# A change to a kernel

A Trainium2 kernel in Tile. Each change is traced through the code before it is run; then its result is given, and at the end why.

## The inputs

From the reference program:

~~~python
D_MODEL = 1024
BATCH = 1
SEQ = 256
DEPTH = 1
HEAD_DIM = 64
NSA_HEADS = 8
NSA_KV_GROUPS = 2
NSA_REP = NSA_HEADS // NSA_KV_GROUPS
CMP_BLOCK = 32
CMP_STRIDE = 16
CMP_HIDDEN = 128
SLC_BLOCK = 64
SLC_TOP = 16
NSA_WINDOW = 512
NSA_QBLOCK = 64
FORCE_SCORE = 1.0e4
DIL_CONFIGS = ((128, 1), (512, 4), (2048, 16))
DIL_GROUPS = 3
DIL_HEADS_PER_GROUP = 4
DIL_HEADS = DIL_GROUPS * DIL_HEADS_PER_GROUP
DIL_QBLOCK = 128
D_FF = 2816
CONV_WIDTH = 3
RMS_EPS = 1e-6
NEG_INF = -1e30
D_IN = (NSA_HEADS * HEAD_DIM + 6 * NSA_KV_GROUPS * HEAD_DIM + 3 * NSA_HEADS
        + 3 * DIL_HEADS * HEAD_DIM + 2 * D_MODEL)
kernel_name = "hybrid_nsa_dilated_gated_merge"
_drawn_inputs = setup_inputs
def setup_inputs(seed: int = 0) -> dict:
    key = jax.random.key(seed)
    ks = jax.random.split(key, 20)
    f = jnp.float32
    dh = HEAD_DIM
    def nrm(k, shape, scale):
        return jax.random.normal(k, shape, f) * scale
    return {
        "x": jax.random.normal(ks[0], (BATCH, SEQ, D_MODEL), f),
        "g_mix": 1.0 + nrm(ks[1], (DEPTH, D_MODEL), 0.01),
        "w_in": nrm(ks[2], (DEPTH, D_MODEL, D_IN), D_MODEL ** -0.5),
        "pe_cmp_k": nrm(ks[3], (DEPTH, CMP_BLOCK, dh), 0.1),
        "w_cmp_k1": nrm(ks[4], (DEPTH, CMP_BLOCK * dh, CMP_HIDDEN), (CMP_BLOCK * dh) ** -0.5),
        "w_cmp_k2": nrm(ks[5], (DEPTH, CMP_HIDDEN, dh), CMP_HIDDEN ** -0.5),
        "pe_cmp_v": nrm(ks[6], (DEPTH, CMP_BLOCK, dh), 0.1),
        "w_cmp_v1": nrm(ks[7], (DEPTH, CMP_BLOCK * dh, CMP_HIDDEN), (CMP_BLOCK * dh) ** -0.5),
        "w_cmp_v2": nrm(ks[8], (DEPTH, CMP_HIDDEN, dh), CMP_HIDDEN ** -0.5),
        "w_proj_nsa": nrm(ks[9], (DEPTH, NSA_HEADS * dh, D_MODEL), (NSA_HEADS * dh) ** -0.5),
        "w_proj_dil": nrm(ks[10], (DEPTH, DIL_HEADS_PER_GROUP * dh, D_MODEL), (DIL_HEADS_PER_GROUP * dh) ** -0.5),
        "w_out": nrm(ks[11], (DEPTH, D_MODEL, D_MODEL), D_MODEL ** -0.5),
        "g_ffn": 1.0 + nrm(ks[12], (DEPTH, D_MODEL), 0.01),
        "w_up": nrm(ks[13], (DEPTH, D_MODEL, 2 * D_FF), D_MODEL ** -0.5),
        "conv_w": nrm(ks[14], (DEPTH, CONV_WIDTH, D_FF), CONV_WIDTH ** -0.5),
        "conv_b": nrm(ks[15], (DEPTH, D_FF), 0.01),
        "w_down": nrm(ks[16], (DEPTH, D_FF, D_MODEL), D_FF ** -0.5),
        "g_final": 1.0 + nrm(ks[17], (D_MODEL,), 0.01),
    }
def setup_inputs(seed=0):
    import zlib
    import numpy as np
    out = dict(_drawn_inputs(seed))
    spreads = {}
    factors = {'g_mix': 8.0,
     'pe_cmp_k': 8.0,
     'pe_cmp_v': 9.743,
     'g_ffn': 30.866,
     'conv_b': 41.613,
     'g_final': 33.064}
    for name, (base, spread) in spreads.items():
        noise = np.random.default_rng([zlib.crc32(name.encode()), seed]).standard_normal(out[name].shape)
        drawn = base * np.exp(spread * noise) if base else spread * noise
        out[name] = __import__('jax').numpy.asarray(drawn.astype(out[name].dtype))
    for name, factor in factors.items():
        out[name] = (out[name] * factor).astype(out[name].dtype)
    return out
~~~

## The kernel

This version passes the check below. Parts that the changes do not touch are left out, as marked.

~~~python
from contextlib import ExitStack
import numpy as np
import concourse.bass as bass
import concourse.bacc as bacc
import concourse.masks as masks
import concourse.tile as tile
from concourse import mybir
from concourse.bass_utils import run_bass_kernel_spmd
F32 = mybir.dt.float32
F32R = mybir.dt.float32r
I32 = mybir.dt.int32
AF = mybir.ActivationFunctionType
OP = mybir.AluOpType
PSUM = bass.MemoryType.PSUM
S = 256
# ... lines 16 to 26 left out
SLOPE_B = [float(s) for s in (2.0 ** (-8.0 * np.arange(1, 13) / 12)).astype(np.float32)]
DIL = [((0, 0), (2, 0)), ((1, 0), (0, 1)), ((2, 1), (1, 1)), ((0, 2), (2, 2)), ((1, 2), (0, 3)), ((2, 3), (1, 3))]
INS = ["x", "g_mix", "w_in", "pe_cmp_k", "w_cmp_k1", "w_cmp_k2", "pe_cmp_v", "w_cmp_v1", "w_cmp_v2",
       "w_proj_nsa", "w_proj_dil", "w_out", "g_ffn", "w_up", "conv_w", "conv_b", "w_down", "g_final"]
def blocks(w):
# ... lines 32 to 39 left out
    for c in (1304, 2072):
        cols = [(c + (4 * g + s) * 64, c + (4 * g + s) * 64 + 64) for pair in DIL for g, s in pair]
# ... lines 42 to 46 left out
    for j in range(NF + LAG):
        if j < NF:
            b += [kc(wu, (c, c + 256)) for c in (j * 256, DFF + j * 256)]
        if j >= LAG:
            b.append(kc(wd[(j - LAG) * 256:(j - LAG + 1) * 256], (0, D)))
    return [m.reshape(128, -1) for m in b]
def small(w):
    def t(v):
        return v.reshape(-1, 128).T
    return np.concatenate([t(w["g_mix"]), t(w["g_ffn"]), t(w["conv_b"]), t(w["conv_w"]), t(w["pe_cmp_k"]),
                           t(w["pe_cmp_v"]), w["w_cmp_k2"][0], w["w_cmp_v2"][0]], axis=1)
class Unit:
    def __init__(self, n, mm, evac=None, split=None, pre=None):
        self.n, self.mm, self.evac, self.split, self.pre = n, mm, evac, split, pre
        self.raw = self.hi = self.lo = None
def build(ctx, tc, a, out):
    nc = tc.nc
    V, A, P, T = nc.vector, nc.scalar, nc.gpsimd, nc.tensor
    const = ctx.enter_context(tc.tile_pool(name="const", bufs=1))
    wraw = ctx.enter_context(tc.tile_pool(name="wraw", bufs=3))
    wsp = ctx.enter_context(tc.tile_pool(name="wsp", bufs=3))
    ps = ctx.enter_context(tc.tile_pool(name="ps", bufs=2, space=PSUM))
    ctx.enter_context(tc.manual_schedule())
    def pd(shape, tag="d"):
        return ps.tile([128] + shape, F32, name="ps_" + tag, tag=tag, bufs=1 if tag == "s" else 2)
    xT = const.tile([128, 8, S], F32, name="xT")
    sm_ = const.tile([128, 264], F32, name="small")
    ident = const.tile([128, 128], F32, name="ident")
    masks.make_identity(nc, ident)
# ... lines 76 to 84 left out
    def split_hi(u, c0=0, c1=None):
        c1 = c1 or u.n
        A.activation(u.hi[:, c0:c1], u.raw[:, c0:c1], AF.Copy)
# ... lines 88 to 110 left out
    def parts(groups, w_stationary=True, start=True, stop=True):
        banks = set()
        for (bank, po, ks) in groups:
            for (wh, wl, xh, xl) in ks:
                for x in (xh, xl):
                    l, r = (wh, x) if w_stationary else (x, wh)
                    T.matmul(po, l, r, start=start and bank not in banks, stop=False, skip_group_check=True)
                    banks.add(bank)
        for (bank, po, ks) in groups:
            for n, (wh, wl, xh, xl) in enumerate(ks):
                l, r = (wl, xh) if w_stationary else (xh, wl)
                T.matmul(po, l, r, start=False, stop=stop and n == len(ks) - 1, skip_group_check=True)
# ... lines 123 to 126 left out
    hTh = const.tile([128, 8, S], F32R, name="hTh")
    hTl = const.tile([128, 8, S], F32R, name="hTl")
# ... lines 129 to 132 left out
    def split_x(kt, g):
        A.activation(hTh[:, kt], xT[:, kt], AF.Copy, scale=g[:, kt:kt + 1])
        V.scalar_tensor_tensor(hTl[:, kt], xT[:, kt], g[:, kt:kt + 1], hTh.bitcast(F32)[:, kt],
                               op0=OP.mult, op1=OP.subtract)
    def mean_sq(acc, tag):
        p = pd([2], tag)
        for t in range(2):
            T.matmul(p[:, t:t + 1], acc[:, t * 128:(t + 1) * 128], inv_d, start=True, stop=True)
        return p
    def rstd_of(p, name):
        rs = const.tile([128, 2], F32, name=name)
        A.activation(rs, p, AF.Identity, bias=epsc)
        P.tensor_tensor(out=rs, in0=rs, in1=nhalf, op=OP.pow)
        return rs
    def rows_of(rs, name, tag):
        p = pd([S], tag)
        for t in range(2):
            T.matmul(p[:, t * 128:(t + 1) * 128], rs[:, t:t + 1].to_broadcast([128, 128]), ident,
                     start=True, stop=True)
        R = const.tile([128, S], F32, name=name)
        A.activation(R, p, AF.Copy)
# ... lines 154 to 156 left out
    st = ExitStack()
    att = st.enter_context(tc.tile_pool(name="att", bufs=1))
    qa = att.tile([128, 4, S], F32, name="qa")
    Vn = att.tile([128, 2, 280], F32, name="Vn")
    qb = att.tile([128, 6, S], F32, name="qb")
    kb = att.tile([128, 6, S], F32, name="kb")
    vb = att.tile([128, 2, 3, 256], F32, name="vb")
    QS = att.tile([128, 8, S], F32R, name="QS")
    KH = att.tile([128, 2, 2, S], F32R, name="KH")
    KL = att.tile([128, 2, S], F32R, name="KL")
    XC = att.tile([128, 4, 520], F32R, name="XC", tag="MB")
    gates = att.tile([128, 2, 24], F32, name="gates")
    oah = att.tile([128, 4, S], F32R, name="oah")
    oal = att.tile([128, 4, S], F32R, name="oal")
    obh = att.tile([128, 2, S], F32R, name="obh")
    obl = att.tile([128, 2, S], F32R, name="obl")
    rt = {}
    def mmT(u, tiles, k, xh, xl, tag="d"):
        p = pd([len(tiles), S], tag)
        wh, wl = w3(u, k)
        parts([(0, p[:, i], [(wh[:, kt, c * 128:c * 128 + 128], wl[:, kt, c * 128:c * 128 + 128], xh[:, kt], xl[:, kt])
                             for kt in range(k)]) for i, c in enumerate(tiles)])
# ... lines 179 to 181 left out
    def mm_chunks(chunks, hooks=()):
        def f(u):
            hk = dict(hooks)
            u.p = pd([2, S])
            wh, wl = w3(u, 8)
            k0 = 0
            for n in chunks:
                for q, (l, r) in enumerate(((wh, hTh), (wl, hTh), (wh, hTl))):
                    for i in range(2):
                        for kt in range(k0, k0 + n):
                            T.matmul(u.p[:, i], l[:, kt, i * 128:i * 128 + 128], r[:, kt],
                                     start=kt == 0 and i == 0 and q == 0, stop=kt == 7 and q == 2,
                                     skip_group_check=True)
# ... lines 195 to 198 left out
    def mm_nat(u, n):
        wh, wl = w3(u, 8)
        if 2 * n <= 512:
            p = pd([2, n])
            u.p = [p[:, 0], p[:, 1]]
        else:
            p = pd([2, 512], "s")
# ... lines 206 to 210 left out
    def ev_cmp(u):
        R = rt["R"]
        t = att.tile([128, 2, 2, 128], F32, name="E", tag="E", bufs=2)
        f = att.tile([128, 4, 256], F32, name="PT", tag="PT", bufs=2)
        for i in range(2):
            p = u.p[:, i].rearrange("p (s two) -> p two s", two=2)
            Rv = R.rearrange("p (s two) -> p two s", two=2)
            for g in range(2):
                for par in range(2):
                    V.tensor_tensor(out=t[par * 64:par * 64 + 64, i, g, :], in0=p[g * 64:g * 64 + 64, par],
                                    in1=Rv[g * 64:g * 64 + 64, par], op=OP.mult)
            for hf in range(2):
                P.tensor_tensor(out=f[:, 2 * i + hf].rearrange("p (c m) -> p c m", m=8),
                                in0=t[:, i].rearrange("p g (c m) -> p (g c) m", m=8),
                                in1=peT[:, None, i * 16 + hf * 8:i * 16 + hf * 8 + 8].to_broadcast([128, 32, 8]),
                                op=OP.add)
        xr["f"] = f
    def split_cmp(i):
        f = xr["f"][:, 2 * i:2 * i + 2]
        hi, lo = XC[:, 2 * i:2 * i + 2, 0:256], XC[:, 2 * i:2 * i + 2, 256:512]
        A.activation(hi, f, AF.Copy)
        P.tensor_sub(lo, f, XC.bitcast(F32)[:, 2 * i:2 * i + 2, 0:256])
    def mm_first(u):
        split_tiles(units[2])
        split_range(units[2], 0, 1120)
        ps_ = [pd([2, S]) for _ in range(2)]
        k0 = 0
        for n in CHUNKS:
            for v in range(2):
# ... lines 240 to 242 left out
                for q, (l, r) in enumerate(((wh, hTh), (wl, hTh), (wh, hTl))):
                    for i in range(2):
                        for kt in range(k0, k0 + n):
                            T.matmul(u.p[:, i], l[:, kt, i * 128:i * 128 + 128], r[:, kt],
                                     start=kt == 0 and i == 0 and q == 0, stop=kt == 7 and q == 2,
                                     skip_group_check=True)
# ... lines 249 to 252 left out
    units.append(Unit(2048, mm_first, ev_cmp))
    def ev_k(dst, lo, n=2, scale=None):
        def f(u):
            if scale is None:
                V.tensor_tensor(out=dst[:, lo:lo + n], in0=u.p, in1=bc(rt["R"], n), op=OP.mult)
            else:
                V.scalar_tensor_tensor(dst[:, lo:lo + n], u.p, scale, bc(rt["R"], n), op0=OP.mult, op1=OP.mult)
# ... lines 260 to 263 left out
    def ev_ka(u):
        k = att.tile([128, 2, S], F32, name="E", tag="E", bufs=2)
        V.tensor_tensor(out=k, in0=u.p, in1=bc(rt["R"], 2), op=OP.mult)
        for g in range(2):
            h = slice(g * 64, g * 64 + 64)
            o = slice(64 - g * 64, 128 - g * 64)
            A.activation(KH[h, g], k[h], AF.Copy)
            V.tensor_sub(KL[h], k[h], KH.bitcast(F32)[h, g])
            A.activation(KH[o, g], k[h], AF.Copy)
    units.append(Unit(2048, lambda u: None, ev_ka))
# ... lines 274 to 277 left out
    def w1_hi(u):
        for i in range(2):
            d, _, r = w1_parts(u, i)
            A.activation(d[:, :, 0], r, AF.Copy)
# ... lines 282 to 285 left out
    def mm_w1(i):
        def f(u):
            if i == 0:
                rt["ph"] = pd([2, 2, 128])
            p = rt["ph"]
            for m in range(16):
# ... lines 292 to 294 left out
                T.matmul(p[0:64, i].rearrange("p h c -> p (h c)"), x, w[:, m % 8], start=m == 0, stop=m == 15,
                         skip_group_check=True)
        return f
    def ev_v(u):
        for t in range(2):
            A.activation(Vn[:, t, :], u.p[t], AF.Copy, scale=rt["rs"][:, t:t + 1])
    def gates_of():
        A.activation(gates, Vn[:, :, 256:280], AF.Exp, scale=-1.0)
        V.tensor_scalar(gates, gates, 1.0, None, op0=OP.add)
        V.reciprocal(gates, gates)
    units.append(Unit(2240, lambda u: mm_nat(u, 280), ev_v))
    def q_parts(i):
        for g in range(2):
            h = slice(g * 64, g * 64 + 64)
            o = slice(64 - g * 64, 128 - g * 64)
            q = slice(g * 4 + 2 * i, g * 4 + 2 * i + 2)
            A.activation(QS[h, q], qa[h, 2 * i:2 * i + 2], AF.Copy)
            V.tensor_sub(QS[o, q], qa[h, 2 * i:2 * i + 2], QS.bitcast(F32)[h, q])
    units.append(Unit(2048, mm_plain, ev_k(qa, 0, scale=-0.125)))
    units.append(Unit(2048, mm_w1(0), split=(w1_hi, w1_lo)))
    units.append(Unit(2048, mm_plain, ev_k(qa, 2, scale=-0.125)))
    units.append(Unit(2048, mm_w1(1), split=(w1_hi, w1_lo)))
    for i in range(3):
        units.append(Unit(2048, mm_plain, ev_k(qb, 2 * i, scale=-0.125)))
    for i in range(3):
        units.append(Unit(2048, mm_plain, ev_k(kb, 2 * i)))
    def ev_vb(i):
        def f(u):
            for t in range(2):
                A.activation(vb[:, t, i, :], u.p[t], AF.Copy, scale=rt["rs"][:, t:t + 1])
        return f
    for i in range(3):
        units.append(Unit(2048, lambda u: mm_nat(u, 256), ev_vb(i)))
    ML = {}
    def ev_ml(i):
        def f(u):
            ab = i // 4
            if i % 4 == 0:
                ML[ab] = att.tile([128, 8, S], F32, name="ML%d" % ab, tag="MA" if ab == 0 else "MB")
            ev_k(ML[ab], 2 * (i % 4))(u)
        return f
    for i in range(8):
        units.append(Unit(2048, mm_plain, ev_ml(i)))
    mixh, mixl = [], []
    def mix_out(i, h):
        if h == 0:
            mixh.append(att.tile([128, 4, S], F32R, name="mixh", tag="E", bufs=2))
            mixl.append(att.tile([128, 4, S], F32R, name="mixl", tag="PT", bufs=2))
        hs = slice(4 * i + 2 * h, 4 * i + 2 * h + 2)
        ho = slice(2 * h, 2 * h + 2)
        m = ML[0][:, hs]
        V.tensor_tensor(out=m, in0=m, in1=ML[1][:, hs], op=OP.add)
        A.activation(mixh[i][:, ho], m, AF.Copy)
        V.tensor_sub(mixl[i][:, ho], m, mixh[i].bitcast(F32)[:, ho])
    def mm_pd(u):
        for h in range(4):
            p = mmT(u, [2 * h, 2 * h + 1], 2, obh, obl, "do"[h % 2])
            mB = ML[1][:, 2 * h:2 * h + 2]
            V.tensor_tensor(out=mB, in0=p, in1=mB, op=OP.mult)
            if h % 2:
                mix_out(0, h // 2)
    def mm_pn(i):
        def f(u):
            for h in range(2):
                p = mmT(u, [2 * h, 2 * h + 1], 4, oah, oal)
                m = ML[0][:, 4 * i + 2 * h:4 * i + 2 * h + 2]
                V.tensor_tensor(out=m, in0=p, in1=m, op=OP.mult)
# ... lines 362 to 364 left out
    units.append(Unit(2048, mm_pn(0)))
    units.append(Unit(2048, mm_pd))
    units.append(Unit(2048, mm_pn(1)))
    def mm_out(u):
        u.p = pd([2, S], "o")
        wh, wl = w3(u, 8)
        for k in range(4):
            for q, (l, r) in enumerate(((wh, mixh), (wl, mixh), (wh, mixl))):
                for i in range(2):
                    for kt in (2 * k, 2 * k + 1):
                        T.matmul(u.p[:, i], l[:, kt, i * 128:i * 128 + 128], r[kt // 4][:, kt % 4],
                                 start=kt == 0 and i == 0 and q == 0, stop=k == 3 and q == 2, skip_group_check=True)
    def ev_out(c):
        def f(u):
            x = xT[:, 2 * c:2 * c + 2]
            V.tensor_tensor(out=x, in0=x, in1=u.p, op=OP.add)
            for k in range(2):
                split_x(2 * c + k, G2)
            if c == 0:
                rt["sqs"] = att.tile([128, 4, 2, S], F32, name="sqs", tag="MA")
            sq = rt["sqs"][:, c]
            P.tensor_tensor(out=sq, in0=x, in1=x, op=OP.mult)
            if c:
                P.tensor_tensor(out=sq, in0=sq, in1=rt["sq"], op=OP.add)
            rt["sq"] = sq
            if c == 3:
                rt["acc2"] = const.tile([128, S], F32, name="acc2")
                P.tensor_tensor(out=rt["acc2"], in0=sq[:, 0], in1=sq[:, 1], op=OP.add)
        return f
    for c in range(4):
        units.append(Unit(2048, mm_out, ev_out(c)))
    ffn = {}
    def ev_u(j):
        def f(u):
            f_ = ffn["pool"]
            U = f_.tile([128, 2, S + 2], F32, name="U", tag="U", bufs=2)
            V.memset(U[:, :, 0:2], 0.0)
            V.tensor_tensor(out=U[:, :, 2:], in0=u.p, in1=bc(rt["R2"], 2), op=OP.mult)
            C = f_.tile([128, 2, S], F32, name="C", tag="C", bufs=2)
            for c in range(2):
                t = 2 * j + c
                A.activation(C[:, c], U[:, c, 2:], AF.Identity, scale=CW(2, t), bias=CB[:, t:t + 1])
            for w in (1, 0):
                for c in range(2):
                    t = 2 * j + c
                    V.scalar_tensor_tensor(C[:, c], U[:, c, w:w + S], CW(w, t), C[:, c], op0=OP.mult, op1=OP.add)
            ffn["C", j] = C
        return f
    def pre_g(j):
        def f(u):
            C = ffn["C", j]
            A.activation(C, C, AF.Gelu_apprx_tanh)
            V.tensor_tensor(out=C, in0=C, in1=bc(rt["R2"], 2), op=OP.mult)
        return f
    def ev_g(j):
        def f(u):
            f_ = ffn["pool"]
            M = f_.tile([128, 2, S], F32, name="M", tag="M", bufs=2)
            V.tensor_tensor(out=M, in0=u.p, in1=ffn["C", j], op=OP.mult)
            ffn["M", j] = M
        return f
    def post_g(j):
        def f():
            f_ = ffn["pool"]
            M = ffn["M", j]
            h = f_.tile([128, 2, S], F32R, name="ah", tag="ah", bufs=4)
            l = f_.tile([128, 2, S], F32R, name="al", tag="al", bufs=4)
            A.activation(h, M, AF.Copy)
# ... lines 433 to 442 left out
    def mm_down(j):
        def f(u):
            if j == 0:
                s2 = pd([2, 512], "s")
                ta = pd([512], "t")
                tb = pd([512], "t")
# ... lines 449 to 465 left out
    for j in range(NF + LAG):
        if j < NF:
            units.append(Unit(2048, mm_up(j, 0), ev_u(j)))
            units.append(Unit(2048, mm_up(j, 1), ev_g(j), pre=pre_g(j)))
        if j >= LAG:
            units.append(downs[j - LAG])
# ... lines 472 to 475 left out
    tabs = {}
# ... lines 477 to 483 left out
    def tables_pool2():
# ... lines 485 to 489 left out
        bi = att.tile([128, 257], I32, name="bi", tag="TB", bufs=2)
        P.iota(bi[:, 0:256], pattern=[[-1, 256]], base=256, channel_multiplier=1)
        P.iota(bi[:, 256:257], pattern=[[0, 1]], base=0, channel_multiplier=1)
        for j in range(4):
            for g in range(2):
                P.tensor_scalar(TC[:, :, j, g, :], cb, SLOPE_A[g * 4 + j], None, op0=OP.mult)
# ... lines 496 to 499 left out
        TA = att.tile([128, 8, 256], F32, name="TA", tag="MA")
        tabs.update(TC=TC, TA=TA, cb=cb, bi=bi)
    def tables_dve():
        M01 = att.tile([128, 2, 16], F32, name="M01")
        V.tensor_scalar(M01, tabs["cb"], 0.0, None, op0=OP.is_ge)
        pi = att.tile([128, 512], I32, name="pi", tag="TB", bufs=2)
        bi = tabs["bi"]
        for i, r in enumerate((4, 16)):
            V.tensor_scalar(pi[:, i * 256:i * 256 + 256], bi[:, 0:256], r - 1, None, op0=OP.bitwise_and)
        V.tensor_scalar(pen[:, 2:4].rearrange("p a b -> p (a b)"), pi, 0.0, BIG, op0=OP.is_gt, op1=OP.mult)
# ... lines 510 to 514 left out
        tabs.update(M01=M01, mg=mg)
# ... lines 516 to 518 left out
    def table(out, slope, kind):
        V.scalar_tensor_tensor(out, base, slope, pen[:, kind], op0=OP.mult, op1=OP.add)
    def nsa_tables(j):
        for h in (j, j + 4):
            table(tabs["TA"][:, h], SLOPE_A[h], 0)
    cmp_ = {}
    def cmp_sum():
        S2 = att.tile([64, 2, 128], F32, name="S2", tag="c1")
        p = rt["ph"][0:64]
        A.activation(S2, p[:, :, 0], AF.Copy)
        V.tensor_tensor(out=S2, in0=p[:, :, 1], in1=S2, op=OP.add)
        cmp_["S2"] = S2
    def cmp_fold():
        cmp_["cm"] = pd([512], "o")
        p = cmp_["cm"][:, 0:64].rearrange("p (i c) -> p i c", i=2)
        for i in range(2):
            T.matmul(p[:, i], cmp_["S2"][:, i], tabs["E2"], start=True, stop=True)
    def cmp_gelu():
        w = att.tile([128, 3, 64], F32, name="gl")
        x, y, e = w[:, 0], w[:, 1], w[:, 2]
        A.activation(x, cmp_["cm"][:, 0:64], AF.Copy)
        V.tensor_tensor(out=y, in0=x, in1=x, op=OP.mult)
        V.tensor_scalar(y, y, 0.044715, 1.0, op0=OP.mult, op1=OP.add)
        V.tensor_tensor(out=y, in0=y, in1=x, op=OP.mult)
        V.tensor_scalar(y, y, -50.0, None, op0=OP.max)
        A.activation(e, y, AF.Exp, scale=-2.0 * float(np.sqrt(2.0 / np.pi)))
        V.tensor_scalar(e, e, 1.0, None, op0=OP.add)
        V.reciprocal(e, e)
        hk = att.tile([128, 32], F32, name="hk")
        hv = att.tile([128, 4, 32], F32, name="hv")
        V.tensor_tensor(out=hk, in0=x[:, 0:32], in1=e[:, 0:32], op=OP.mult)
        V.tensor_tensor(out=hv, in0=x[:, None, 32:64].to_broadcast([128, 4, 32]),
                        in1=e[:, None, 32:64].to_broadcast([128, 4, 32]), op=OP.mult)
        cmp_["hk"], cmp_["hv"] = hk, hv
    def cmp_kv():
        p = cmp_["cm"][:, 64:224]
        for g in range(2):
            T.matmul(p[g * 64:g * 64 + 64, 0:32], w2[:, 0, :], cmp_["hk"], start=True, stop=True)
        T.matmul(p[:, 64:128], cmp_["hv"].rearrange("p r c -> p (r c)"), w2[:, 1, :], start=True, stop=True)
        cmp_["pkv"] = p
    def cmp_kv_ev():
        p = cmp_["pkv"]
        kc = cmp_["kc"]
        for g in range(2):
            V.tensor_copy(kc[g * 64:g * 64 + 64, g * 16:g * 16 + 16], p[g * 64:g * 64 + 64, g * 16:g * 16 + 16])
        vc = att.tile([128, 2, 64], F32, name="vc")
        for g in range(2):
            V.tensor_scalar(vc[:, g, :], p[:, 64:128], tabs["mg"][:, g:g + 1], None, op0=OP.mult)
        cmp_["vc"] = vc
    class Cmp:
        def qk(self):
            p = cmp_["cm"][:, 256:512].rearrange("p (t j c) -> p t j c", t=2, j=4)
            for t in range(2):
                for j in range(4):
                    T.matmul(p[:, t, j], qa[:, j, t * 128:(t + 1) * 128], cmp_["kc"], start=True, stop=True)
            self.p = p
        def sm(self):
            E = att.tile([128, 2, 8, 16], F32, name="Ec", tag="c1")
            st_ = att.tile([128, 3, 2, 8], F32, name="cst")
            mn, dn, f = st_[:, 0], st_[:, 1], st_[:, 2]
            V.tensor_tensor(out=E, in0=self.p.rearrange("p t j (g c) -> p t (j g) c", g=2),
                            in1=tabs["TC"].rearrange("p t j g c -> p t (j g) c"), op=OP.add)
            V.tensor_reduce(out=mn, in_=E, op=OP.min, axis=mybir.AxisListType.X)
            V.tensor_tensor(out=E, in0=E, in1=mn[:, :, :, None].to_broadcast([128, 2, 8, 16]), op=OP.subtract)
            A.activation(E, E, AF.Exp, scale=-1.0)
            self.E, self.dn, self.f = E, dn, f
        def sm2(self):
            E, dn, f = self.E, self.dn, self.f
            for t in range(2):
                V.tensor_tensor(out=E[:, t], in0=E[:, t], in1=tabs["M01"][:, t, None, :].to_broadcast([128, 8, 16]),
                                op=OP.mult)
            V.tensor_reduce(out=dn, in_=E, op=OP.add, axis=mybir.AxisListType.X)
            V.tensor_scalar(dn, dn, 1e-30, None, op0=OP.max)
            V.reciprocal(dn, dn)
            for t in range(2):
                V.tensor_tensor(out=f[:, t].rearrange("p (j g) -> p j g", g=2),
                                in0=dn[:, t].rearrange("p (j g) -> p j g", g=2),
                                in1=gates[:, t].rearrange("p (g j b) -> p j g b", g=2, j=4)[:, :, :, 0], op=OP.mult)
            V.tensor_tensor(out=E, in0=E, in1=f[:, :, :, None].to_broadcast([128, 2, 8, 16]), op=OP.mult)
        def tr(self):
            p = pd([S], "t")
            for t in range(2):
                T.transpose(p[:, t * 128:(t + 1) * 128], self.E[:, t].rearrange("p h c -> p (h c)"), ident)
            self.pt = p
        def te(self):
            pT = att.tile([128, S], F32, name="pcT")
            V.tensor_copy(pT, self.pt)
            cmp_["pT"] = pT
        def pv(self):
            pass
        def fin(self):
# ... lines 610 to 755 stand in the diff
    loaded = 3
    u0, u1 = units[0], units[1]
    def load_to(n):
        nonlocal loaded
        while loaded < min(n, len(units)):
            load_unit(units[loaded])
            loaded += 1
    for u in (u0, u1):
        u.raw = wraw.tile([128, UW], F32, name="raw", tag="raw")
        split_tiles(u)
    wm = att.tile([128, 512], F32, name="PT", tag="PT", bufs=2)
    V.memset(wm, 0.0)
    nc.scalar.dma_start(sm_, a["small"])
    pre = att.tile([128, 1], F32, name="pre")
    A.activation(pre, wm[:, 0:1], AF.Exp)
    pw = pd([512], "t")
    for n in (512, 512):
        T.matmul(pw[:, :n], wm[:, :128], wm[:, :n], start=True, stop=True)
    k0 = 0
    for n in CHUNKS:
        nc.sync.dma_start(xT[:, k0:k0 + n], a["xT"][:, k0:k0 + n])
        for u in (u0, u1):
            load_range(u, k0 * 256, (k0 + n) * 256)
        k0 += n
    kc0 = att.tile([128, 32], F32, name="kc0")
    V.memset(kc0, 0.0)
    cmp_["kc"] = kc0
    for i in range(4):
        V.memset(XC.bitcast(F32)[:, i, 512:520], 0.0)
    E2 = att.tile([64, 32], F32, name="E2")
    V.tensor_tensor(out=E2, in0=ident[0:64, 0:32], in1=ident[0:64, 32:64], op=OP.add)
    tabs["E2"] = E2
    tables_pool1()
    units[2].raw = wraw.tile([128, UW], F32, name="raw", tag="raw")
    for c in (0, 1120):
        load_range(units[2], c, c + 1120)
    sq1 = att.tile([128, 8, S], F32, name="sq1", tag="MA")
    k0 = 0
    for n in CHUNKS:
        for kt in range(k0, k0 + n):
            split_x(kt, G1)
        for u in (u0, u1):
            split_range(u, k0 * 256, (k0 + n) * 256)
        k0 += n
    for c in range(4):
        q = sq1[:, 2 * c:2 * c + 2]
        P.tensor_tensor(out=q, in0=xT[:, 2 * c:2 * c + 2], in1=xT[:, 2 * c:2 * c + 2], op=OP.mult)
        if c:
            P.tensor_tensor(out=q, in0=q, in1=sq1[:, 2 * c - 2:2 * c], op=OP.add)
# ... lines 805 to 813 stand in the diff
    for i, u in enumerate(units):
        load_to(i + LA)
        for it in at(i - 3):
            it.fin()
        for it in at(i - 2):
            it.te()
        for it in at(i - 1):
            it.sm()
        if i == 8:
            cmp_gelu()
        if i != 1:
            lo_of(i + 1)
        for it in at(i - 1):
            it.sm2()
        if i == 4:
            q_parts(0)
        if i == 5:
            gates_of()
        if i == 7:
# ... lines 833 to 840 stand in the diff
        if i == NFIRST:
            st.close()
            ffn["pool"] = ctx.enter_context(tc.tile_pool(name="ffn", bufs=1))
            gf = ffn["pool"].tile([128, D], F32, name="gf")
            nc.scalar.dma_start(gf, bass.AP(tensor=a["g_final"].tensor, offset=a["g_final"].offset,
                                            ap=[[0, 128], [1, D]]))
            X = ffn["pool"].tile([128, 2, D], F32, name="X")
            sq = ffn["pool"].tile([128, 512], F32, name="sq")
        if 24 <= i <= 26:
            hi_of(i + 2)
        u.mm(u)
        if i == 1:
            rt["R"] = rows_of(rt["rs"], "R", "o")
            u0.evac(u0)
        if not 24 <= i <= 26 and i:
            hi_of(i + 2)
        if i == 1:
            u1.evac(u1)
            split_cmp(0)
# ... lines 860 to 866 stand in the diff
        if i == 9:
            q_parts(1)
        if i == NFIRST + 1:
            rt["R2"] = rows_of(rt["rs2"], "R2", "o")
            units[NFIRST].evac(units[NFIRST])
        if post:
            post.pop()()
        if u.pre:
            u.pre(u)
        if u.evac and i not in (0, 1, NFIRST):
            u.evac(u)
        if u.pre:
            post.append(post_g(len([q for q in units[:i] if q.pre])))
        for it in at(i - 2):
            it.pv()
        for it in at(i - 1):
            it.tr()
        for it in at(i):
            it.qk()
        if i == 7:
# ... lines 887 to 894 stand in the diff
            p = pd([512], "o")
            for c in range(4):
                T.transpose(p[:, c * 128:c * 128 + 128], xT[:, 4 * h + c, t * 128:(t + 1) * 128], ident)
            A.activation(X[:, t, h * 512:(h + 1) * 512], p, AF.Copy)
    ss3 = const.tile([128, 5], F32, name="ss3")
    rs3 = const.tile([128, 2], F32, name="rs3")
    nss = 0
    for ch in range(2):
        for t in range(2):
            for j in (NF - 2, NF - 1):
                mm_down_part(downs[j], j, [(t, ch)])
            r = rs3[:, t:t + 1]
            w = 256 if ch and t else 512
            cols = range(ch * 512, ch * 512 + 512, w)
            for c in cols:
                xs = X[:, t, c:c + w]
                V.tensor_tensor(out=xs, in0=xs, in1=ffn["y"][t][ch][:, c % 512:c % 512 + w], op=OP.add)
            for c in cols:
                ss = ss3[:, nss:nss + 1]
                nss += 1
                xs = X[:, t, c:c + w]
                if c == 768:
                    V.tensor_tensor_reduce(out=sq[:, w:2 * w], in0=xs, in1=xs, scale=1.0 / D, scalar=0.0,
                                           op0=OP.mult, op1=OP.add, accum_out=ss)
                else:
                    A.activation(sq[:, :w], xs, AF.Square, scale=1.0 / 32, accum_out=ss)
                P.tensor_tensor(out=r, in0=r if ch else epsc, in1=ss, op=OP.add)
            if ch:
                P.tensor_tensor(out=r, in0=r, in1=nhalf[:, 0:1], op=OP.pow)
            for c in cols:
                xs = X[:, t, c:c + w]
                V.tensor_tensor(out=xs, in0=xs, in1=gf[:, c:c + w], op=OP.mult)
            if ch:
                o = out[0, t * 128:(t + 1) * 128]
                c = 384 if t else 640
                V.tensor_scalar(X[:, t, c:], X[:, t, c:], r, None, op0=OP.mult)
                nc.sync.dma_start(o[:, c:], X[:, t, c:])
                A.activation(X[:, t, :c], X[:, t, :c], AF.Copy, scale=r)
                (nc.scalar if t else nc.sync).dma_start(o[:, :c], X[:, t, :c])
def kernel(**inputs):
    nc = bacc.Bacc("TRN2", target_bir_lowering=False, num_devices=1)
    arrays, aps = {}, {}
    w = {name: np.asarray(inputs[name]) for name in INS}
    laid = {"xT": np.ascontiguousarray(w["x"][0].T.reshape(8, 128, S).transpose(1, 0, 2)),
            "small": np.ascontiguousarray(small(w)),
            "wts": np.concatenate([b.reshape(-1) for b in blocks(w)]),
            "g_final": np.ascontiguousarray(w["g_final"])}
    for name, v in laid.items():
        arrays[f"in_{name}_dram"] = v
        aps[name] = nc.dram_tensor(f"in_{name}_dram", v.shape, mybir.dt.from_np(v.dtype), kind="ExternalInput").ap()
    out = nc.dram_tensor("out_0_dram", (1, S, D), F32, kind="ExternalOutput").ap()
    with tile.TileContext(nc) as tc, ExitStack() as ctx:
        build(ctx, tc, aps, out)
    r = run_bass_kernel_spmd(nc, [arrays], core_ids=[0])
    return r.results[0]["out_0_dram"]
~~~

## The check

Each version is built for the chip and then run in the instruction-level simulator with its race detector on. The run must end, and the outputs must be finite and agree with the reference within bounds. A version can fail by a data race, a semaphore race, a deadlock, NaN or inf, wrong values, a read of memory that it has not written, or a refusal by the build. The simulator fills memory that was never written with NaN and refuses most reads of bytes that still belong to an earlier tile. Tile gives a tile its slot at its first write; tiles of one tag take their slots in the order in which the code first writes them, while other ready work may be reordered; a deadlock over slots is found when the kernel is built. The race detector takes semaphore waits and drains, with what follows from them, as order. Queue order serves between TensorE's matmuls and transposes, except in the row-tile case below; on another engine it does not order a compute instruction's write after an earlier compute instruction's read, whatever the distance. It also counts as data races, when nothing orders them, two engines on one PSUM bank and 32-partition quadrant, reads included; two matmuls from different row tiles of one tiling mode into one bank and quadrant; and two Pool instructions in which different Q7 cores both read or both write the same 16 partitions, the cores being counted from each operand's start partition. A wait on an engine's compute instruction covers its earlier compute instructions. Most reads of SBUF or PSUM bytes last written under another tensor's name are refused, padding included.

## Change 1, to the kernel above

~~~diff
--- before.py
+++ after.py
@@ -610,146 +610,159 @@
             pass
     oA, oB = {}, {}
     class Nsa:
-        def __init__(self, j, t):
-            self.j, self.t, self.nk = j, t, 128 * (t + 1)
+        def __init__(self, js, t):
+            self.js, self.t, self.nk = js, t, 128 * (t + 1)
+            self.n = 4 * len(js)
         def qk(self):
-            j, t, nk = self.j, self.t, self.nk
+            js, t, nk = self.js, self.t, self.nk
             self.s = pd([2, 512], "s")
-            o = [self.s[:, g, :2 * nk].rearrange("p (b k) -> p b k", b=2) for g in range(2)]
-            q = [QS[:, g * 4 + j, t * 128:(t + 1) * 128] for g in range(2)]
-            for g in range(2):
-                T.matmul(o[g], q[g], KH[:, g, :, :nk], start=True, stop=False)
-            for g in range(2):
-                h = slice(g * 64, g * 64 + 64)
-                T.matmul(o[g], q[g][h], KL[h, :, :nk], start=False, stop=True)
+            w = 2 * nk
+            for c, j in enumerate(js):
+                o = [self.s[:, g, c * w:c * w + w].rearrange("p (b k) -> p b k", b=2) for g in range(2)]
+                q = [QS[:, g * 4 + j, t * 128:(t + 1) * 128] for g in range(2)]
+                for g in range(2):
+                    T.matmul(o[g], q[g], KH[:, g, :, :nk], start=c == 0, stop=False, skip_group_check=True)
+                for g in range(2):
+                    h = slice(g * 64, g * 64 + 64)
+                    T.matmul(o[g], q[g][h], KL[h, :, :nk], start=False, stop=True, skip_group_check=True)
         def sm(self):
-            j, t, nk = self.j, self.t, self.nk
+            js, t, nk, n = self.js, self.t, self.nk, self.n
             E = att.tile([128, 1024], F32, name="E", tag="E", bufs=2)
-            self.E = E[:, :4 * nk].rearrange("p (a k) -> p a k", a=4)
-            st_ = att.tile([128, 12], F32, name="ast", tag="ast", bufs=2)
-            mn, dn, f = st_[:, 0:4], st_[:, 4:8], st_[:, 8:12]
-            if t == 1 and j:
-                nsa_tables(j)
-            for g in range(2):
-                for b in range(2):
-                    i = 2 * g + b
-                    V.tensor_tensor_reduce(out=self.E[:, i], in0=self.s[:, g, b * nk:(b + 1) * nk],
-                                           in1=tabs["TA"][:, g * 4 + j, 256 - nk:256], scale=1.0, scalar=3e38,
-                                           op0=OP.add, op1=OP.min, accum_out=mn[:, i:i + 1])
-            for i in range(4):
+            self.E = E[:, :n * nk].rearrange("p (a k) -> p a k", a=n)
+            st_ = att.tile([128, 24], F32, name="ast", tag="ast", bufs=2)
+            mn, dn = st_[:, 0:n], st_[:, 8:8 + n]
+            for c, j in enumerate(js):
+                if t == 1:
+                    nsa_tables(j)
+                for g in range(2):
+                    for b in range(2):
+                        i = 4 * c + 2 * g + b
+                        V.tensor_tensor_reduce(out=self.E[:, i],
+                                               in0=self.s[:, g, (2 * c + b) * nk:(2 * c + b + 1) * nk],
+                                               in1=tabs["TA"][:, g * 4 + j, 256 - nk:256], scale=1.0, scalar=3e38,
+                                               op0=OP.add, op1=OP.min, accum_out=mn[:, i:i + 1])
+            for i in range(n):
                 A.activation(self.E[:, i], self.E[:, i], AF.Exp, bias=mn[:, i:i + 1], scale=-1.0,
                              accum_out=dn[:, i:i + 1])
             self.st = st_
         def sm2(self):
-            j, t, nk = self.j, self.t, self.nk
-            dn, f = self.st[:, 4:8], self.st[:, 8:12]
+            js, t, n = self.js, self.t, self.n
+            dn, f = self.st[:, 8:8 + n], self.st[:, 16:16 + n]
             V.tensor_scalar(dn, dn, 1e-30, None, op0=OP.max)
             V.reciprocal(dn, dn)
-            gt = gates[:, t].rearrange("p (g j b) -> p g j b", g=2, j=4)[:, :, j, 1:3]
-            V.tensor_tensor(out=f.rearrange("p (g b) -> p g b", g=2), in0=dn.rearrange("p (g b) -> p g b", g=2),
-                            in1=gt, op=OP.mult)
-            for i in range(4):
+            for c, j in enumerate(js):
+                gt = gates[:, t].rearrange("p (g j b) -> p g j b", g=2, j=4)[:, :, j, 1:3]
+                V.tensor_tensor(out=f[:, 4 * c:4 * c + 4].rearrange("p (g b) -> p g b", g=2),
+                                in0=dn[:, 4 * c:4 * c + 4].rearrange("p (g b) -> p g b", g=2), in1=gt, op=OP.mult)
+            for i in range(n):
                 V.tensor_scalar(self.E[:, i], self.E[:, i], f[:, i:i + 1], None, op0=OP.mult)
         def tr(self):
-            n = self.nk // 128
+            self.sl = [(c, k, b, g) for c in range(len(self.js)) for k in range(self.nk // 128)
+                       for b in range(2) for g in range(2)]
             self.pt = []
-            sl = [(g, b, k) for k in range(n) for b in range(2) for g in range(2)]
-            for q in range(n):
+            for q in range(2):
                 p = pd([4, 128], "t")
-                for i, (g, b, k) in enumerate(sl[4 * q:4 * q + 4]):
-                    T.transpose(p[:, i], self.E[:, 2 * g + b, k * 128:(k + 1) * 128], ident)
+                for i, (c, k, b, g) in enumerate(self.sl[4 * q:4 * q + 4]):
+                    T.transpose(p[:, i], self.E[:, 4 * c + 2 * g + b, k * 128:(k + 1) * 128], ident)
                 self.pt.append(p)
         def te(self):
-            n = self.nk // 128
             self.PT = att.tile([128, 8, 128], F32, name="PT", tag="PT", bufs=2)
-            for q in range(n):
-                if q == 0:
-                    A.activation(self.PT[:, 0:4], self.pt[0], AF.Copy)
-                else:
-                    V.tensor_copy(self.PT[:, 4:8], self.pt[1])
+            A.activation(self.PT[:, 0:4], self.pt[0], AF.Copy)
+            V.tensor_copy(self.PT[:, 4:8], self.pt[1])
         def pv(self):
-            j, t = self.j, self.t
+            js, t = self.js, self.t
             if t == 1:
-                oA[j] = pd([S], "o")
-            n = self.nk // 128
-            i = 0
-            for k in range(n):
-                for b in range(2):
-                    for g in range(2):
-                        T.matmul(oA[j][g * 64:g * 64 + 64, t * 128:(t + 1) * 128],
-                                 Vn[:, k, b * 128 + g * 64:b * 128 + g * 64 + 64], self.PT[:, i],
-                                 start=t == 1 and i < 2, stop=False, skip_group_check=True)
-                        i += 1
-            if t == 0 and j:
-                cmp_pv(j)
+                oA[js[0]] = pd([S], "o")
+            for i, (c, k, b, g) in enumerate(self.sl):
+                T.matmul(oA[js[c]][g * 64:g * 64 + 64, t * 128:(t + 1) * 128],
+                         Vn[:, k, b * 128 + g * 64:b * 128 + g * 64 + 64], self.PT[:, i],
+                         start=t == 1 and i < 2, stop=False, skip_group_check=True)
+            if t == 0:
+                for j in js:
+                    T.matmul(oA[j], cmp_["vc"][j * 32:j * 32 + 32].rearrange("p g d -> p (g d)"),
+                             cmp_["pT"][j * 32:j * 32 + 32, :], start=False, stop=True, skip_group_check=True,
+                             tile_position=(j * 32, 0))
         def fin(self):
-            if self.t == 0 and self.j:
-                nsa_out(self.j)
-    def cmp_pv(j):
-        T.matmul(oA[j], cmp_["vc"][j * 32:j * 32 + 32].rearrange("p g d -> p (g d)"),
-                 cmp_["pT"][j * 32:j * 32 + 32, :], start=False, stop=True, skip_group_check=True,
-                 tile_position=(j * 32, 0))
-    def nsa_out(j):
-        A.activation(oah[:, j], oA[j], AF.Copy)
-        V.tensor_sub(oal[:, j], oA[j], oah.bitcast(F32)[:, j])
+            if self.t == 0:
+                for j in self.js:
+                    A.activation(oah[:, j], oA[j], AF.Copy)
+                    V.tensor_sub(oal[:, j], oA[j], oah.bitcast(F32)[:, j])
+    GRP = [(0, 1, 2), (2, 0, 1)]
     class Dil:
-        def __init__(self, s, t):
-            self.s, self.t, self.nk = s, t, 128 * (t + 1)
+        def __init__(self, ss, t):
+            self.ss, self.t, self.nk = ss, t, 128 * (t + 1)
         def qk(self):
-            s, t, nk = self.s, self.t, self.nk
-            pf = pd([2, 512], "s")
-            self.ps = pf.rearrange("p b c -> p (b c)")[:, :768].rearrange("p (g k) -> p g k", g=3)[:, :, :nk]
-            for g in (0, 2, 1):
-                i = [(g, s) in pair for pair in DIL].index(True)
-                h = DIL[i].index((g, s)) * 64
-                T.matmul(self.ps[:, g], qb[h:h + 64, i, t * 128:(t + 1) * 128], kb[h:h + 64, i, :nk],
+            ss, t, nk = self.ss, self.t, self.nk
+            pf = pd([2, 512], "s").rearrange("p b c -> p (b c)")
+            self.ps = [pf[:, 256 * (s % 2):256 * (s % 2) + 768].rearrange("p (g k) -> p g k", g=3)
+                       [:, :, 256 - nk if s % 2 else 0:256 if s % 2 else nk] for s in ss]
+            todo = []
+            for c, s in enumerate(ss):
+                for q, g in enumerate(GRP[s % 2]):
+                    i = [(g, s) in pair for pair in DIL].index(True)
+                    todo.append((i, DIL[i].index((g, s)), c, q))
+            if t == 0:
+                todo.sort()
+            else:
+                todo = [todo[q] for q in ((1, 0, 2) if ss[0] % 2 else (0, 2, 1))]
+            for i, up, c, q in todo:
+                h = up * 64
+                T.matmul(self.ps[c][:, q], qb[h:h + 64, i, t * 128:(t + 1) * 128], kb[h:h + 64, i, :nk],
                          start=True, stop=True)
         def sm(self):
-            s, t, nk = self.s, self.t, self.nk
+            ss, t, nk = self.ss, self.t, self.nk
             E = att.tile([128, 1024], F32, name="E", tag="E", bufs=2)
-            self.E = E[:, :3 * nk].rearrange("p (g k) -> p g k", g=3)
-            st_ = att.tile([128, 12], F32, name="ast", tag="ast", bufs=2)
-            mn, dn = st_[:, 0:1], st_[:, 4:5]
-            if t == 1:
-                tabs["TB"] = att.tile([128, 3, 256], F32, name="TB", tag="TB", bufs=2)
-                for g in range(3):
-                    table(tabs["TB"][:, g], SLOPE_B[g * 4 + s], g + 1)
-            V.tensor_tensor_reduce(out=self.E, in0=self.ps, in1=tabs["TB"][:, :, 256 - nk:256], scale=1.0,
-                                   scalar=3e38, op0=OP.add, op1=OP.min, accum_out=mn)
-            A.activation(self.E, self.E, AF.Exp, bias=mn, scale=-1.0, accum_out=dn)
-            self.dn = dn
+            self.E = E[:, :3 * len(ss) * nk].rearrange("p (c g k) -> p c g k", c=len(ss), g=3)
+            st_ = att.tile([128, 24], F32, name="ast", tag="ast", bufs=2)
+            self.dn = st_[:, 8:8 + len(ss)]
+            for c, s in enumerate(ss):
+                mn = st_[:, c:c + 1]
+                if t == 1:
+                    tabs["TB", s] = att.tile([128, 3, 256], F32, name="TB", tag="TB", bufs=2)
+                    for q, g in enumerate(GRP[s % 2]):
+                        table(tabs["TB", s][:, q], SLOPE_B[g * 4 + s], g + 1)
+                V.tensor_tensor_reduce(out=self.E[:, c], in0=self.ps[c], in1=tabs["TB", s][:, :, 256 - nk:256],
+                                       scale=1.0, scalar=3e38, op0=OP.add, op1=OP.min, accum_out=mn)
+                A.activation(self.E[:, c], self.E[:, c], AF.Exp, bias=mn, scale=-1.0, accum_out=self.dn[:, c:c + 1])
         def sm2(self):
             dn = self.dn
             V.tensor_scalar(dn, dn, 1e-30, None, op0=OP.max)
             V.reciprocal(dn, dn)
-            V.tensor_scalar(self.E, self.E, dn, None, op0=OP.mult)
+            for c in range(len(self.ss)):
+                V.tensor_scalar(self.E[:, c], self.E[:, c], dn[:, c:c + 1], None, op0=OP.mult)
         def tr(self):
-            n = self.nk // 128
-            self.sl = [(g, k) for k in range(n) for g in range(3)]
+            self.sl = [(c, k, q) for k in range(self.nk // 128) for q in range(3) for c in range(len(self.ss))]
             self.pt = []
-            for i in range(0, len(self.sl), 4):
+            for i in range(0, 6, 4):
                 p = pd([4, 128], "t")
-                for q, (g, k) in enumerate(self.sl[i:i + 4]):
-                    T.transpose(p[:, q], self.E[:, g, k * 128:(k + 1) * 128], ident)
+                for n, (c, k, q) in enumerate(self.sl[i:i + 4]):
+                    T.transpose(p[:, n], self.E[:, c, q, k * 128:(k + 1) * 128], ident)
                 self.pt.append(p)
         def te(self):
             self.PT = att.tile([128, 8, 128], F32, name="PT", tag="PT", bufs=2)
-            n = len(self.sl)
-            A.activation(self.PT[:, 0:min(4, n)], self.pt[0][:, :min(4, n)], AF.Copy)
-            if n > 4:
-                V.tensor_copy(self.PT[:, 4:n], self.pt[1][:, :n - 4])
+            A.activation(self.PT[:, 0:4], self.pt[0], AF.Copy)
+            V.tensor_copy(self.PT[:, 4:6], self.pt[1][:, :2])
         def pv(self):
-            s, t = self.s, self.t
-            if s % 2 == 0 and t == 1:
-                oB[s // 2] = pd([S], "o")
-            o = oB[s // 2]
-            h = slice((s % 2) * 64, (s % 2) * 64 + 64)
-            for i, (g, k) in enumerate(self.sl):
-                T.matmul(o[h, t * 128:(t + 1) * 128], vb[:, k, g, s * 64:s * 64 + 64], self.PT[:, i],
-                         start=i == 0, stop=i == len(self.sl) - 1, skip_group_check=True)
+            ss, t = self.ss, self.t
+            mine = {s: [(self.PT[:, i], k, GRP[s % 2][q]) for i, (c, k, q) in enumerate(self.sl) if ss[c] == s]
+                    for s in ss}
+            if t == 1:
+                if ss[0] % 2 == 0:
+                    oB["held"] = mine
+                    return
+                mine = {**oB["held"], **mine}
+                oB[ss[0] // 2] = pd([S], "o")
+            o = oB[ss[0] // 2]
+            n = 3 * (t + 1)
+            for i in range(n):
+                for s, sl in mine.items():
+                    pt, k, g = sl[i]
+                    h = slice((s % 2) * 64, (s % 2) * 64 + 64)
+                    T.matmul(o[h, t * 128:(t + 1) * 128], vb[:, k, g, s * 64:s * 64 + 64], pt,
+                             start=i == 0, stop=i == n - 1, skip_group_check=True)
         def fin(self):
-            if self.s % 2 and self.t == 0:
-                j = self.s // 2
+            if self.t == 0:
+                j = self.ss[0] // 2
                 A.activation(obh[:, j], oB[j], AF.Copy)
                 V.tensor_sub(obl[:, j], oB[j], obh.bitcast(F32)[:, j])
     LA = 5
@@ -805,9 +818,9 @@
     rt["acc1"] = sq1[:, 0]
     P.tensor_tensor(out=rt["acc1"], in0=sq1[:, 6], in1=sq1[:, 7], op=OP.add)
     items = {9: [Cmp()]}
-    seq = [Nsa(j, t) for j in range(4) for t in (1, 0)] + [Dil(s, t) for s in range(4) for t in (1, 0)]
+    seq = [c(h, t) for c in (Nsa, Dil) for q in (0, 2) for h, t in (((q,), 1), ((q + 1,), 1), ((q, q + 1), 0))]
     for n, it in enumerate(seq):
-        items.setdefault(6 + n, []).append(it)
+        items.setdefault(10 + n, []).append(it)
     def at(i):
         return items.get(i, [])
     post = []
@@ -833,8 +846,6 @@
             cmp_sum()
         if i == 9:
             cmp_kv_ev()
-        if i == 12:
-            nsa_out(0)
         if i in (23, 24):
             m = ML[i - 23]
             A.activation(m, m, AF.Sigmoid)
@@ -860,7 +871,6 @@
             split_cmp(1)
         if i == 4:
             tables_pool2()
-            nsa_tables(0)
         if i == 8:
             tables_dve()
             tables_pool3()
@@ -887,8 +897,6 @@
             cmp_fold()
         if i == 8:
             cmp_kv()
-        if i == 11:
-            cmp_pv(0)
         if i - NFIRST in (4, 5, 6, 9):
             q = min(i - NFIRST - 4, 3)
             t, h = q // 2, q % 2
~~~

### Trace

1. Hunks in order.
- Hunk 1, `Nsa`: takes a tuple `js`. A t=0 item covers two heads in one tile of tag "s", with `start=c == 0`. "ast" grows to 24 columns. `tr` always takes two "t" tiles. The compressed matmul moves into `pv`, the `oah`/`oal` writes into `fin`.
- Hunk 1, `Dil`: takes `ss`. New score layout in "s" with `GRP` and a new matmul order. `tabs["TB", s]` is per head. `pv` of an even head at t=1 is held back to the next item.
- Hunk 2: 12 items instead of 16, starting at iteration 10 instead of 6.
- Hunks 3 to 5: remove `nsa_out(0)`, `nsa_tables(0)`, `cmp_pv(0)`.

2. Schedule. qk runs at: 10 N(0,t1), 11 N(1,t1), 12 N(0+1,t0), 13 N(2), 14 N(3), 15 N(2+3), 16 D(0), 17 D(1), 18 D(0+1), 19 D(2), 20 D(3), 21 D(2+3). The last item was at 6+15=21 before, so the final `fin` stays at 24. For an item at a: sm and tr at a+1, te and pv at a+2, fin at a+3.

3. Writers before first reads.
- `QS`: `q_parts(1)` at 9, first read of j=2 at 13.
- TA: `nsa_tables(j)` runs in sm of every t=1 item (11, 12, 14, 15), before the pair reads at 13 and 16. `pen[:, 2:4]` comes from `tables_dve` at 8. The writers of `base` and `pen[:, 0:2]` are left out; `nsa_tables(0)` only moves later.
- `vc` is written at 9, `pcT` at 11 (Cmp.te), first read in pv at 14.
- `vb`: units count as 0 cmp, 1 ka, 2 v, 3-6 qa/w1, 7-9 qb, 10-12 kb, 13-15 vb, 16-23 ML; appends in left-out lines would shift this. First `vb` read is now at 19, previously 16. `kb` is first read at 16, previously 14.

4. Tag "MA" (bufs=1): sq1, TA, then ML0, first written by the evac of unit 16. Does TA's last read come before? The last Nsa item has qk at 15, sm at 16, and `for it in at(i - 1): it.sm()` precedes `u.evac(u)` in iteration 16, both on VectorE. TA is free in time, with no margin if left-out units only push ML later.

5. Nsa.qk, pair, nk=128, w=256. `self.s[:, g]` is bank g, 512 fp32. c=0 writes columns 0:256 with start, then KL adds. c=1 writes 256:512 with start=False. The Trainium skill, "PSUM — Partial Sum Buffer", states that `first_mm` clears the bits of the whole bank on the written quadrants, and that a later matmul overwrites where the bit is clear. c=0 writes 128 partitions, so c=1 overwrites and its KL matmul adds. sm reads `(2 * c + b) * nk`, which is 0, 128, 256, 384, matching `c * w + b * nk`. Row tiles: bank 0 gets KL from rows 0:64 only, bank 1 from rows 64:128 only, with full-height matmuls between.

6. Sizes. n=8, E uses 8×128=1024. `mn` 0:8, `dn` 8:16, `f` 16:24. `sl` has 8 entries for both t (1×2×2×2 and 2×1×2×2). E index `4c+2g+b` agrees in sm and tr; `f` is laid out (g b) per c, the same order. PSUM tags keep their sizes; SBUF grows by 64 bytes.

7. Tag "o", bufs=2. First writes: cm (step `cmp_fold`), oA[0] at 12, oA[1] at 13, oA[2] at 15, oA[3] at 16, oB[0] at 19, oB[1] at 22. oA[1] needs cm's slot: cm's last read is Cmp.sm at 10. oA[2] at pv of 15 needs oA[0], read by fin at the top of 15. oA[3] needs oA[1], read in the same fin. oB[0] needs oA[2], fin at 18. No cycle of slots.

8. Nsa.pv values. t=1, i=0,1 are g=0,1 with start, clearing quadrants 0-1 and 2-3 of the bank. At t=0 columns 0:128 have clear bits, so b=0 overwrites and b=1 adds. The compressed matmul adds over all 256 columns. In the pair loop j=0 uses `tile_position=(0, 0)` into oA[0], and j=1 uses (32, 0) into oA[1]. These are different row tiles, but two live "o" tiles, so different banks. Each bank gets one 32-row-mode matmul per tile; j=2 reuses j=0's slot only after the fin readers release it.

9. Dil.qk layout. An even head has base 0: q at columns 0, 256, 512, width nk. An odd head has base 256, offset 256-nk. For the pair, even occupies 0:128, 256:384, 512:640; odd occupies 384:512, 640:768, 896:1024. Disjoint; no output crosses column 512. Every matmul is start/stop, so clearing bits harms no data.

10. Does a bank receive both 64-row tiles? From `DIL`:
- s=0: g0 (i0, lower), g1 (i1, lower), g2 (i0, upper).
- s=1: g0 (i1, upper), g1 (i2, upper), g2 (i2, lower).
Even head, q=g: q0, q1 in bank 0, both lower; q2 in bank 1, upper. Odd head, `GRP` (2,0,1): q0=g2 at column 256+ in bank 0, lower; q1=g0 and q2=g1 in bank 1, upper. So bank 0 takes only rows 0:64 and bank 1 only rows 64:128. s=2 and s=3 repeat the pattern with i=3..5: (0,2) lower, (1,2) lower, (2,2) upper; (2,3) lower, (0,3) upper, (1,3) upper. The row-tile hazard that the same skill page warns of does not arise.

11. Across "s" tiles (bufs=1): Nsa's KL used g=0 lower in bank 0 and g=1 upper in bank 1, the same assignment, and each reuse of an Nsa or Dil tile's slot waits on the VectorE readers of the earlier tile.

12. Tag "TB", bufs=2: bi, pi (read at 8), TB0 at 17, TB1 at 18, both read at 19. TB2 is written in sm at 20, after those reads on VectorE; TB3 at 21. Table q uses `GRP[s % 2][q]`, the same g as scores and `mine`.

13. Held PT, tag "PT", bufs=2. PT(16) is written in te at 18 and held. PT(17) is written at 19, and pv at 19 reads both. PT(18) at te of 20 takes PT(16)'s slot, whose readers were issued at 19. PT(19) is written at 21, PT(20) at 22, both read at 22, PT(21) at 23. Never three live. `mixl` comes after unit 24. PT slots 0:6 are written, and `sl` has 6 entries in both cases.

14. Dil.pv. At 19 `mine` holds s=0 and s=1; `oB[1 // 2]` is created. The two groups interleave in one bank on partitions 0:64 and 64:128, different quadrants, each with its own start at i=0. n=6 matches six entries. At t=0 start clears bits while the finished columns 128:256 keep their data; n=3 matches three entries per head. At 22 the held dict is s=2's.

15. Tag "E", bufs=2: E(a) is written at a+1 and last read by tr at a+1; one allocation per iteration. "t": two tiles per iteration, read by te before the next tr. te reads `pt[0]` on ScalarE and `pt[1]` on VectorE, separate banks.

16. Removed blocks carried no explicit waits; dependencies come from tile accesses, and their instructions reappear at 11, 14 and 15. The new `skip_group_check=True` covers the shared-bank groups in qk.

17. Forecast. No fault follows from the printed lines. The riskiest new access is the paired Dil.qk into "s", closed by `GRP = [(0, 1, 2), (2, 0, 1)]` with the base `256 * (s % 2)`, which keeps one row tile per bank. Next is the TA to ML0 handover at 16, closed by sm preceding evac. The version is expected to pass.

Verdict before the run: it passes the check (chance of passing: 82 in 100).

### Result

The version passed the check. It also gave the right result on a Trainium2 chip.

## Why change 1 passed

A near version failed with a data race:

~~~text
PsumBankConflict: PSUM bank conflict (core 0): PE WRITE(ps_s_1615) and the earlier PE WRITE(ps_s_1615) both use PSUM bank 6, partitions 0-31, and nothing orders them: the earlier instruction is PE instruction #963 and engine PE is only synchronized with PE instructions through #898. PSUM collision: two Tensor Engine matmuls from different row tiles (stationary operands at SBUF partitions 0 and 64, tiling mode 64x128) write the same PSUM bank quadrant (partitions 0-127 and 0-127) without ordering. The PE array runs different row tiles of one tiling mode concurrently; on trn2 this is NRT error 1004 (PSUM_COLLISION) at 4 or more fp32 columns per matmul and silently wrong sums at 1-2 columns.
[cut]
~~~

From that version to this one:

~~~diff
--- before.py
+++ after.py
@@ -695,7 +695,6 @@
             ss, t, nk = self.ss, self.t, self.nk
             pf = pd([2, 512], "s").rearrange("p b c -> p (b c)")
-            self.ps = [pf[:, 0:768].rearrange("p (g k) -> p g k", g=3)[:, :, :nk]]
-            if t == 0:
-                self.ps.append(pf[:, 256:1024].rearrange("p (g k) -> p g k", g=3)[:, :, 128:])
+            self.ps = [pf[:, 256 * (s % 2):256 * (s % 2) + 768].rearrange("p (g k) -> p g k", g=3)
+                       [:, :, 256 - nk if s % 2 else 0:256 if s % 2 else nk] for s in ss]
             todo = []
             for c, s in enumerate(ss):
@@ -706,5 +705,5 @@
                 todo.sort()
             else:
-                todo = [todo[q] for q in (0, 2, 1)]
+                todo = [todo[q] for q in ((1, 0, 2) if ss[0] % 2 else (0, 2, 1))]
             for i, up, c, q in todo:
                 h = up * 64
~~~

The weakest place is `Dil.qk`. Its 64-row matmuls take operands from partitions 0:64 or 64:128 and all write one tile of tag "s", two banks wide. The deciding rule is in the message and in the Trainium skill, "PSUM — Partial Sum Buffer", which agree: different row tiles of one tiling mode must not write one bank and quadrant unordered.

For an odd head `GRP` is (2, 0, 1), and `DIL` puts those groups on lower, upper, upper partitions. The base `256 * (s % 2)` places them at t=1 in columns 256:512, 512:768 and 768:1024. The first bank then gets only lower-row matmuls and the second only upper-row ones, as for even heads and for pairs.

The near version used `pf[:, 0:768]` for every single-head item. An odd head then wrote q=0 (lower) to 0:256 and q=1 (upper) to 256:512, both in the first bank. The differing lines change only single odd heads, and no other bank there gets both row tiles, so that is the pair reported on `ps_s_1615`, bank 6: "stationary operands at SBUF partitions 0 and 64, tiling mode 64x128". Disjoint columns do not help, since the conflict is per bank and quadrant.

The kernel before the change also used base 0, but in plain group order. An odd head had both upper groups in the first bank and the lower group alone in the second.

This version also ran correctly on the chip; the near version on the chip is not run.

The trace in hindsight. Step 10 decided it, with the columns of step 9: the lower or upper half of every (g, s) matches `DIL`, and the base `256 * (s % 2)`, which step 17 named, is what the near version lacked for single odd heads.

Steps 3 and 4 rested on left-out lines: the unit numbering and the writers of `base` and `pen[:, 0:2]`. Step 16 rested on a guess about what `skip_group_check=True` permits. The pass shows that none of these broke the kernel, nor did the TA to ML0 handover or the held PT tile under `bufs=2`; it does not show the left-out lines themselves.

To carry over. When a change reorders or repacks 64-row matmul outputs inside one multi-bank PSUM tile, list for every variant of the item (even head, odd head, pair) each matmul's operand start partition and output bank. Confirm that no bank and quadrant receives both row tiles of one tiling mode without a wait or an explicit drain between them.
